# Reordering around the hand-over from the output projection to the feed-forward start: the last token tiles' modulation splits, early weight splits, and the issue order in start()

A Trainium2 kernel in Tile, reviewed for correctness before it was run.

## The reference

~~~python
import math
import jax, jax.numpy as jnp
from jax import lax
import numpy as np
D_MODEL = 1024
BATCH = 1
SEQ = 128
DEPTH = 1
DEC_BATCH = 1
DEC_SEQ = 512
PAST_LEN = 128
GRID_W = 64
N_HEADS = 8
HEAD_DIM = 64
V_DIM = 2 * HEAD_DIM
D_ATTN = N_HEADS * 2 * HEAD_DIM
N_POOL_GROUPS = 4
POOL_WINDOWS = (2, 4, 8, 16)
D_POOL = D_MODEL // 2
POOL_GROUP_DIM = D_POOL // N_POOL_GROUPS
D_FF = 2816
CONV_W = 3
ROPE_BASE = 10000.0
Q_BLOCK = 128
EPS = 1e-6
D_IN = D_POOL + 3 * D_ATTN + 2 * D_MODEL
kernel_name = "hybrid_pool_diffattn_prefix_dit_step"
def rms_norm(x, g):
    xf = x.astype(jnp.float32)
    y = xf * lax.rsqrt(jnp.mean(xf * xf, axis=-1, keepdims=True) + EPS)
    return (y * g.astype(jnp.float32)).astype(x.dtype)
def modulate(x, g, shift, scale):
    return rms_norm(x, g) * (1 + scale[:, None, :]) + shift[:, None, :]
def rope_2d(x):
    n_tok = x.shape[1]
    rows = n_tok // GRID_W
    row = jnp.repeat(jnp.arange(rows, dtype=jnp.float32), GRID_W)
    col = jnp.tile(jnp.arange(GRID_W, dtype=jnp.float32), rows)
    n_freq = HEAD_DIM // 4
    inv = ROPE_BASE ** (-jnp.arange(n_freq, dtype=jnp.float32) / n_freq)
    ang = jnp.stack([row[:, None] * inv, col[:, None] * inv], axis=1)
    cos = jnp.cos(ang)[None, :, None, None]
    sin = jnp.sin(ang)[None, :, None, None]
    xr = x.astype(jnp.float32).reshape(x.shape[:-1] + (2, 2, n_freq))
    x1 = xr[..., 0, :]
    x2 = xr[..., 1, :]
    out = jnp.stack([x1 * cos - x2 * sin, x2 * cos + x1 * sin], axis=-2)
    return out.reshape(x.shape).astype(x.dtype)
def multi_pool(u, w_pool, pool_scale):
    B, S, _ = u.shape
    ug = u.astype(jnp.float32).reshape(B, S, N_POOL_GROUPS, POOL_GROUP_DIM)
    cs = jnp.concatenate([jnp.zeros((B, 1, N_POOL_GROUPS, POOL_GROUP_DIM), jnp.float32),
                          jnp.cumsum(ug, axis=1)], axis=1)
    t = jnp.arange(S)
    outs = []
    for gi, w in enumerate(POOL_WINDOWS):
        lo = jnp.clip(t - w // 2, 0, S)
        hi = jnp.clip(t + (w - w // 2), 0, S)
        csg = cs[:, :, gi]
        s = jnp.take(csg, hi, axis=1) - jnp.take(csg, lo, axis=1)
        cnt = (hi - lo).astype(jnp.float32)[None, :, None]
        outs.append(s / cnt - ug[:, :, gi])
    pooled = jnp.stack(outs, axis=2)
    mixed = jnp.einsum('bsgc,gce->bsge', pooled, w_pool.astype(jnp.float32)).reshape(B, S, D_POOL)
    return (mixed * pool_scale.astype(jnp.float32)).astype(u.dtype)
def diff_attention(q, k, v, lam):
    B, S = q.shape[0], q.shape[1]
    nb = S // Q_BLOCK
    qb = q.reshape(B, nb, Q_BLOCK, N_HEADS, 2, HEAD_DIM).swapaxes(0, 1)
    scale = HEAD_DIM ** -0.5
    vf = v.astype(jnp.float32)
    def block(qi):
        s = jnp.einsum('bqhmd,bkhmd->bhmqk', qi, k).astype(jnp.float32) * scale
        p = jax.nn.softmax(s, axis=-1)
        a = p[:, :, 0] - lam * p[:, :, 1]
        return jnp.einsum('bhqk,bkhe->bqhe', a, vf)
    o = lax.map(block, qb)
    return o.swapaxes(0, 1).reshape(B, S, N_HEADS, V_DIM)
def dwconv3(a, w, b):
    ap = jnp.pad(a, ((0, 0), (1, 1), (0, 0)))
    return ap[:, :-2] * w[0] + ap[:, 1:-1] * w[1] + ap[:, 2:] * w[2] + b
def trunk_layer(x, mod, lam_init, w_in, w_pool, pool_scale, w_proj_a, w_proj_b, w_out,
                lam_q1, lam_k1, lam_q2, lam_k2, subln_w, norm1_w, norm2_w,
                w_ffn_in, ffn_conv_w, ffn_conv_b, w_ffn_out, ctx_k=None, ctx_v=None):
    B, S, _ = x.shape
    shift1, scale1, gate1, shift2, scale2, gate2 = jnp.split(mod, 6, axis=-1)
    h = modulate(x, norm1_w, shift1, scale1)
    proj = h @ w_in
    u, q, k, v, gates = jnp.split(
        proj, [D_POOL, D_POOL + D_ATTN, D_POOL + 2 * D_ATTN, D_POOL + 3 * D_ATTN], axis=-1)
    q = q.reshape(B, S, N_HEADS, 2, HEAD_DIM)
    k = k.reshape(B, S, N_HEADS, 2, HEAD_DIM)
    v = v.reshape(B, S, N_HEADS, V_DIM)
    y_a = multi_pool(u, w_pool, pool_scale) @ w_proj_a
    lam = (jnp.exp(jnp.sum(lam_q1.astype(jnp.float32) * lam_k1.astype(jnp.float32)))
           - jnp.exp(jnp.sum(lam_q2.astype(jnp.float32) * lam_k2.astype(jnp.float32)))
           + lam_init)
    if ctx_k is None:
        attn = diff_attention(q, k, v, lam)
    else:
        q = rope_2d(q)
        k_lat = rope_2d(k)
        k_all = jnp.concatenate([ctx_k.astype(k_lat.dtype), k_lat], axis=1)
        v_all = jnp.concatenate([ctx_v.astype(v.dtype), v], axis=1)
        attn = diff_attention(q, k_all, v_all, lam)
    o = rms_norm(attn, subln_w) * (1 - lam_init)
    y_b = o.reshape(B, S, D_ATTN).astype(x.dtype) @ w_proj_b
    g_a, g_b = jnp.split(jax.nn.sigmoid(gates), 2, axis=-1)
    x = x + gate1[:, None, :] * ((g_a * y_a + g_b * y_b) @ w_out)
    h = modulate(x, norm2_w, shift2, scale2)
    a, up = jnp.split(h @ w_ffn_in, 2, axis=-1)
    a = dwconv3(a, ffn_conv_w, ffn_conv_b)
    x = x + gate2[:, None, :] * ((jax.nn.silu(a) * up) @ w_ffn_out)
    return x, k, v
def setup_inputs(seed: int = 0) -> dict:
    key = jax.random.key(seed)
    ks = jax.random.split(key, 26)
    nrm = jax.random.normal
    f32 = jnp.float32
    return {
        "x_prompt": nrm(ks[0], (BATCH, SEQ, D_MODEL), f32),
        "x_sample": nrm(ks[1], (DEC_BATCH, DEC_SEQ, D_MODEL), f32),
        "cache_k": nrm(ks[2], (DEC_BATCH, DEPTH, PAST_LEN, N_HEADS, 2, HEAD_DIM), f32),
        "cache_v": nrm(ks[3], (DEC_BATCH, DEPTH, PAST_LEN, N_HEADS, V_DIM), f32),
        "c": nrm(ks[4], (DEC_BATCH, D_MODEL), f32),
        "c_ctx": nrm(ks[5], (D_MODEL,), f32),
        "w_ada": nrm(ks[6], (DEPTH, D_MODEL, 6 * D_MODEL), f32) * D_MODEL ** -0.5,
        "b_ada": nrm(ks[7], (DEPTH, 6 * D_MODEL), f32) * 0.01,
        "w_in": nrm(ks[8], (DEPTH, D_MODEL, D_IN), f32) * D_MODEL ** -0.5,
        "w_pool": nrm(ks[9], (DEPTH, N_POOL_GROUPS, POOL_GROUP_DIM, POOL_GROUP_DIM), f32) * POOL_GROUP_DIM ** -0.5,
        "pool_scale": 1.0 + 0.1 * nrm(ks[10], (DEPTH, D_POOL), f32),
        "w_proj_a": nrm(ks[11], (DEPTH, D_POOL, D_MODEL), f32) * D_POOL ** -0.5,
        "w_proj_b": nrm(ks[12], (DEPTH, D_ATTN, D_MODEL), f32) * D_ATTN ** -0.5,
        "w_out": nrm(ks[13], (DEPTH, D_MODEL, D_MODEL), f32) * D_MODEL ** -0.5,
        "lam_q1": nrm(ks[14], (DEPTH, HEAD_DIM), f32) * 0.1,
        "lam_k1": nrm(ks[15], (DEPTH, HEAD_DIM), f32) * 0.1,
        "lam_q2": nrm(ks[16], (DEPTH, HEAD_DIM), f32) * 0.1,
        "lam_k2": nrm(ks[17], (DEPTH, HEAD_DIM), f32) * 0.1,
        "subln_w": 1.0 + 0.1 * nrm(ks[18], (DEPTH, V_DIM), f32),
        "norm1_w": 1.0 + 0.1 * nrm(ks[19], (DEPTH, D_MODEL), f32),
        "norm2_w": 1.0 + 0.1 * nrm(ks[20], (DEPTH, D_MODEL), f32),
        "w_ffn_in": nrm(ks[21], (DEPTH, D_MODEL, 2 * D_FF), f32) * D_MODEL ** -0.5,
        "ffn_conv_w": nrm(ks[22], (DEPTH, CONV_W, D_FF), f32) * CONV_W ** -0.5,
        "ffn_conv_b": nrm(ks[23], (DEPTH, D_FF), f32) * 0.01,
        "w_ffn_out": nrm(ks[24], (DEPTH, D_FF, D_MODEL), f32) * D_FF ** -0.5,
        "final_norm_w": 1.0 + 0.1 * nrm(ks[25], (D_MODEL,), f32),
    }
def reference(x_prompt, x_sample, cache_k, cache_v, c, c_ctx, w_ada, b_ada, w_in, w_pool, pool_scale,
              w_proj_a, w_proj_b, w_out, lam_q1, lam_k1, lam_q2, lam_k2, subln_w, norm1_w, norm2_w,
              w_ffn_in, ffn_conv_w, ffn_conv_b, w_ffn_out, final_norm_w):
    xp = x_prompt
    xs = x_sample
    k_list = []
    v_list = []
    for i in range(DEPTH):
        lam_init = 0.8 - 0.6 * math.exp(-0.3 * i)
        mod_ctx = jax.nn.silu(c_ctx)[None, :] @ w_ada[i] + b_ada[i]
        mod_lat = jax.nn.silu(c) @ w_ada[i] + b_ada[i]
        layer_w = dict(w_in=w_in[i], w_pool=w_pool[i], pool_scale=pool_scale[i], w_proj_a=w_proj_a[i],
                       w_proj_b=w_proj_b[i], w_out=w_out[i], lam_q1=lam_q1[i], lam_k1=lam_k1[i],
                       lam_q2=lam_q2[i], lam_k2=lam_k2[i], subln_w=subln_w[i], norm1_w=norm1_w[i],
                       norm2_w=norm2_w[i], w_ffn_in=w_ffn_in[i], ffn_conv_w=ffn_conv_w[i],
                       ffn_conv_b=ffn_conv_b[i], w_ffn_out=w_ffn_out[i])
        xp, k_ctx, v_ctx = trunk_layer(xp, mod_ctx, lam_init, **layer_w)
        k_list.append(k_ctx)
        v_list.append(v_ctx)
        xs, _, _ = trunk_layer(xs, mod_lat, lam_init, ctx_k=cache_k[:, i], ctx_v=cache_v[:, i], **layer_w)
    y_prompt = rms_norm(xp, final_norm_w)
    y_sample = rms_norm(xs, final_norm_w)
    new_cache_k = jnp.stack(k_list, axis=1)
    new_cache_v = jnp.stack(v_list, axis=1)
    return (y_prompt, y_sample, new_cache_k, new_cache_v)
_drawn_inputs = setup_inputs
def setup_inputs(seed=0):
    import zlib
    import numpy as np
    out = dict(_drawn_inputs(seed))
    spreads = {}
    factors = {'b_ada': 3.771,
     'lam_q1': 200.0,
     'ffn_conv_b': 8.0,
     'cache_k': 3.519,
     'cache_v': 3.011,
     'lam_q2': 5.131}
    for name, (base, spread) in spreads.items():
        noise = np.random.default_rng([zlib.crc32(name.encode()), seed]).standard_normal(out[name].shape)
        drawn = base * np.exp(spread * noise) if base else spread * noise
        out[name] = __import__('jax').numpy.asarray(drawn.astype(out[name].dtype))
    for name, factor in factors.items():
        out[name] = (out[name] * factor).astype(out[name].dtype)
    return out
~~~

## The kernel before

This version passed the check below.

Parts that the change does not touch are left out, as marked.

~~~python
import math
from contextlib import ExitStack
import numpy as np
import concourse.bass as bass
import concourse.tile as tile
from concourse import mybir
from concourse._compat import with_exitstack
from concourse.masks import make_identity
F32 = mybir.dt.float32
F32R = mybir.dt.float32r
AF = mybir.ActivationFunctionType
ALU = mybir.AluOpType
AX = mybir.AxisListType
PSUM = bass.MemoryType.PSUM
P = 128
D = 1024
KD = D // P
LAT = 512
PRO = 128
TOK = LAT + PRO
HALF = TOK // 2
NT = TOK // P
NH = 8
HD = 64
NG = 4
FF = 2816
NF = FF // P
GRID_W = 64
EPS = 1e-6
LAM_INIT = 0.8 - 0.6 * math.exp(-0.3 * 0)
COL_U, COL_Q, COL_K, COL_V, COL_G = 0, 512, 1536, 2560, 3584
# ... lines 32 to 58 left out
def trunk_kernel(ctx: ExitStack, tc: tile.TileContext, a: dict, o: list):
# ... lines 60 to 76 left out
    const = ctx.enter_context(tc.tile_pool(name="const", bufs=1))
    wpool = ctx.enter_context(tc.tile_pool(name="wpool", bufs=4))
    res = ctx.enter_context(tc.tile_pool(name="res", bufs=1))
    psB = ctx.enter_context(tc.tile_pool(name="psB", bufs=2, space=PSUM))
    pairs = ExitStack()
    psS = pairs.enter_context(tc.tile_pool(name="psS", bufs=2, space=PSUM, reuse_waits="tile"))
    psP = pairs.enter_context(tc.tile_pool(name="psP", bufs=1, space=PSUM, reuse_waits="tile"))
    turn = [0]
    def bankS(name):
        return psS.tile([P, 2, 512], F32, tag="S", name=name)
    def bankP(name):
        return psP.tile([P, 2, 512], F32, tag="P", name=name)
# ... lines 89 to 91 left out
    def bank1(name):
        return psB.tile([P, 512], F32, tag="B", name=name)
# ... lines 94 to 97 left out
    def wload(src, shape, name, eng=nc.vector):
        n = shape[0] * shape[1]
        raw = wpool.tile([P, 1024], F32, tag="raw", name=f"raw_{name}", bufs=3)
        rv = raw[:, :n]
        nc.sync.dma_start(rv.rearrange("p (a b) -> p a b", a=shape[0]), src)
        hi = wpool.tile([P, 1024], F32R, tag="whi", name=f"whi_{name}")
        lo = wpool.tile([P, 1024], F32R, tag="wlo", name=f"wlo_{name}")
        nc.scalar.copy(hi[:, :n], rv)
        eng.tensor_tensor(lo[:, :n], rv, f(hi[:, :n]), ALU.subtract)
        return (hi[:, :n].rearrange("p (a b) -> p a b", a=shape[0]),
                lo[:, :n].rearrange("p (a b) -> p a b", a=shape[0]))
    def wcols(w, c0, ncol, k0, nk, name, eng=nc.vector):
        src = w[k0 * P:(k0 + nk) * P, c0:c0 + ncol].rearrange("(k p) n -> p k n", p=P)
# ... lines 111 to 147 left out
    ident = const.tile([P, P], F32, tag="ident", name="ident")
    make_identity(nc, ident)
    eps = const.tile([P, 1], F32, tag="eps", name="eps")
    nc.vector.memset(eps, EPS)
    one = const.tile([P, 1], F32, tag="one", name="one")
    nc.vector.memset(one, 1.0)
    onerow = const.tile([P, 15], F32R, tag="onerow", name="onerow")
    nc.vector.tensor_scalar(onerow, ident[:, 0:1].to_broadcast([P, 15]), 0.0, None, ALU.mult)
    nc.vector.tensor_copy(onerow[:, 7:8], one)
    ones = const.tile([P, P], F32R, tag="ones", name="ones")
    nc.vector.tensor_copy(ones, one.to_broadcast([P, P]))
    sel5 = const.tile([5, 2], F32, tag="sel5", name="sel5")
    vcol = const.tile([P, V_END], F32, tag="vcol", name="vcol")
    sc = const.tile([P, 2, KD], F32, tag="silu", name="silu")
    cst = const.tile([P, KD, 4], F32R, tag="cst", name="cst")
    rcp = const.tile([P, NG, 2, 8], F32, tag="rcp", name="rcp")
    neglam = const.tile([P, 1], F32, tag="neglam", name="neglam")
    sub8 = const.tile([P, 1], F32, tag="sub8", name="sub8")
    modc = {n: const.tile([P, KD, 2], F32, tag=n, name=n) for n in ("sc1", "sh1", "sc2", "sh2")}
    hT = [res.tile([P, KD, TOK], F32R, tag=f"r{i}", name=f"hT{i}") for i in range(2)]
# ... lines 168 to 177 left out
    def ada_acc(pool, col, hf, name, tag="acc", part=None):
        c0 = col + hf * 512
        acc = pool.tile([P, 2, 512], F32, tag=tag, name=f"acc_{name}{hf}", bufs=2)
# ... lines 181 to 183 left out
        for u in range(4):
            raw = wpool.tile([P, 2, 512], F32, tag="raw", name=f"raw_{name}{hf}{u}", bufs=3)
            nc.sync.dma_start(raw, w_ada[2 * u * P:(2 * u + 2) * P, c0:c0 + 512].rearrange("(k p) n -> p k n", p=P))
            for ki in range(2):
                for c in range(2):
                    w = sc[:, c, 2 * u + ki:2 * u + ki + 1]
                    if c and part:
                        y = pool.tile([P, 512], F32, tag=part, name=f"part_{name}{hf}{u}{ki}")
# ... lines 192 to 196 left out
    def acc_split(acc, name):
        hi = wpool.tile([P, 2, 512], F32R, tag="whi", name=f"bh_{name}")
        lo = wpool.tile([P, 2, 512], F32R, tag="wlo", name=f"bl_{name}")
        nc.scalar.copy(hi, acc)
        nc.vector.tensor_tensor(lo, acc, f(hi), ALU.subtract)
        return hi, lo
    def acc_rows(acc, i, ps):
        for n, x in enumerate(acc_split(acc, f"n2{i}")):
# ... lines 205 to 207 left out
    def rows_cols(pool, ps):
        rows = pool.tile([8, 512], F32, tag="n2rows", name="n2rows", bufs=1)
# ... lines 210 to 219 left out
    def acc_bcast(acc, dst, cols, name):
        hi, lo = acc_split(acc, name)
        for c in range(2):
            pb = bank1(f"pb_{name}{c}")
            mm(pb, ones, hi[:, c, :], True, False)
            mm(pb, ones, lo[:, c, :], False, True)
            nc.scalar.copy(dst[c][:, cols], pb)
            if c == 0:
                yield
    def rstd_of(pool, ss, name, n=1):
        r = pool.tile([P, n], F32, tag="rstd", name=f"rstd_{name}", bufs=4)
# ... lines 231 to 233 left out
    with tc.tile_pool(name="boot", bufs=1, reuse_waits="tile") as boot:
        chunks = [(which, col, q) for q in range(4) for which, col in (("sh1", 0), ("sc1", D))]
        XT_ACT = (0, 1, 2, 3)
        H_POOL = (7,)
        BOOT = ("n0 i0 n1 x0 i1 n2 x1 y0 i2 n3 x2 n4 i3 a00 y1 i4 y2 x3 a01 y3 d10 x4 d11 l10 r0 s0 l11 c0 a10 z0 u0 "
# ... lines 239 to 243 left out
        vc_ = boot.tile([16, P], F32, tag="vc", name="vc")
        vr = boot.tile([V_END - 16, P], F32, tag="vr", name="vr")
# ... lines 246 to 248 left out
        for t in range(NT):
            xn.append(boot.tile([P, D], F32, tag="xn", name=f"xn{t}", bufs=NT))
# ... lines 251 to 259 left out
        def ada_load(which, col, q):
            c0 = col + q * 256
            for u in range(2):
                r = boot.tile([P, 4, 256], F32, tag="araw", name=f"araw_{which}{q}{u}", bufs=16)
                nc.sync.dma_start(r, w_ada[4 * u * P:(4 * u + 4) * P, c0:c0 + 256].rearrange("(k p) n -> p k n", p=P))
                araw[which, q, u] = r
        def w_load(i):
            raw = wraw[i] = wpool.tile([P, 1024], F32, tag="raw", name=f"raw_first{i}", bufs=3)
# ... lines 268 to 275 left out
        for which, col, q in chunks:
            arow[which, q] = boot.tile([5, 256], F32, tag="rows", name=f"rows_{which}{q}", bufs=8)
# ... lines 278 to 283 left out
        warm = boot.tile([P, 2], F32, tag="warm", name="warm")
# ... lines 285 to 290 left out
        cck = boot.tile([P, KD, 4], F32, tag="cck", name="cck")
# ... lines 292 to 296 left out
        xT = res.tile([P, KD, TOK], F32, tag="r2", name="xT")
        SS, TURN, SPLIT, SUM, STEP, FIRST = {}, {}, {}, {}, {}, {}
        def x_square(t):
            junk = boot.tile([P, D], F32, tag="junk", name=f"junk{t}")
            SS[t] = boot.tile([P, 1], F32, tag="ss", name=f"ss{t}", bufs=NT)
# ... lines 302 to 318 left out
        def ada_hi(i):
            i, u = divmod(i, 10)
            which, _, q = chunks[i]
            if q:
                SPLIT[i, u] = [boot.tile([P, 4, 256], F32R, tag=t, name=f"{t}_{which}{q}{u}", bufs=n)
                               for t, n in (("xn", NT), ("araw", 16))]
            else:
                SPLIT[i, u] = [wpool.tile([P, 4, 256], F32R, tag=t, name=f"{t}_{which}{q}{u}") for t in ("whi", "wlo")]
# ... lines 327 to 350 left out
        SEG = (0, slice(0, LAT)), (1, slice(LAT, TOK))
# ... lines 352 to 362 left out
        def w_hi(i):
            FIRST[i] = [wpool.tile([P, KD, P], F32R, tag=t, name=f"{t}_first{i}") for t in ("whi", "wlo")]
            pin(nc.scalar.copy(FIRST[i][0].rearrange("p k n -> p (k n)"), wraw[i]))
        def w_lo(i):
            hi, lo = (x.rearrange("p k n -> p (k n)") for x in FIRST[i])
            pin(nc.gpsimd.tensor_tensor(lo, wraw[i], f(hi), ALU.subtract))
        def part(j, k):
            if k == 0:
# ... lines 371 to 384 left out
    oraw = res.tile([P, NH, TOK], F32, tag="r2", name="oraw")
    hctx = ExitStack()
    hp_ = hctx.enter_context(tc.tile_pool(name="hp", bufs=1, reuse_waits="tile", side="right"))
    PADW = 8 + LAT + 16 + PRO + 8
    U = {}
    onecol = hp_.tile([P, 79], F32R, tag="onecol", name="onecol")
    nc.vector.tensor_scalar(onecol, ident[:, 0:1].to_broadcast([P, 79]), 0.0, None, ALU.mult)
    nc.vector.tensor_copy(onecol[:, 39:40], one)
    ssq = hp_.tile([40, HALF], F32, tag="ssq", name="ssq")
    SHUF = [i ^ 16 for i in range(32)]
    KEYS = P + TOK
    PBUFS = 7
    MIX = "u0 8g n0 1g n1 2g m0 4g n2 u1 1g n3 1g m1 2g n4 1g n5 1g u2 1g m2 2g n6 1g n7 u3 1g m3 14g"
    PHASES = (
# ... lines 399 to 414 left out
    def gate_sig(j, i):
        s = tmp.tile([P, TOK], F32, tag="t1", name=f"sg{i}{j}")
# ... lines 417 to 427 left out
    def gate_steps(n):
        for _ in range(n):
            next(gate, None)
    with tc.tile_pool(name="att", bufs=2, reuse_waits="tile") as att:
        cos = hp_.tile([P, LAT], F32, tag="u2", name="cos")
        sin = hp_.tile([P, LAT], F32, tag="u3", name="sin")
        CK, CV = {}, {}
        def cache_load(kind, i):
            src, dst, n = {"ck": (cache_k, CK, 2), "cv": (cache_v, CV, 1)}[kind]
            dst[i] = att.tile([P, 256], F32, tag=kind, name=f"{kind}{i}", bufs=n)
            nc.sync.dma_start(dst[i], src[:, i * 256:(i + 1) * 256])
        def load_attention():
# ... lines 440 to 443 left out
            lamv = att.tile([P, 4, HD], F32, tag="rsh", name="lamv")
# ... lines 445 to 447 left out
            lprod = att.tile([P, 2, HD], F32, tag="ry", name="lprod")
            lsum = att.tile([P, 2], F32, tag="z", name="lsum", bufs=4)
# ... lines 450 to 455 left out
        def rope(ps, name, scale):
            sh = att.tile([P, TOK], F32, tag="rsh", name=f"rsh_{name}")[:, :LAT]
            y_ = att.tile([P, TOK], F32, tag="ry", name=f"ry_{name}")
# ... lines 459 to 469 left out
        def q_part(h, ps=None, bank=bankP):
# ... lines 471 to 475 left out
            qd = [att.tile([P, TOK], F32R, tag=f"qd{m}", name=f"qd{m}_{h}") for m in range(2)]
# ... lines 477 to 482 left out
        def MAPS(pair):
            lo, hi = slice(0, HD), slice(HD, P)
            return (lo, hi, pair[0]), (hi, lo, pair[1])
        def k_tiles(h):
            K[h] = [hp_.tile([P, KEYS], F32R, tag=f"ks{m}", name=f"ks{m}_{h}", bufs=2) for m in range(2)]
# ... lines 488 to 491 left out
        def between(h, bank=bankS):
# ... lines 493 to 502 left out
            if 0 <= h < NH:
                nk = att.tile([P, P], F32, tag="nk", name=f"nk{h}", bufs=1)
# ... lines 505 to 522 left out
        def v_part(hp):
            w = weights("v", hp)
            c0 = hp * 256
            vp = [[att.tile([P, n, 256], F32R, tag=f"v{i}{j}", name=f"v{i}{j}_{hp}", bufs=1)
# ... lines 527 to 531 left out
            for j, ts in enumerate(((0, 1), (2, 3), (4,))):
# ... lines 533 to 542 left out
                if j == 2:
                    nv = att.tile([P, 256], F32, tag="nk", name=f"nv{hp}", bufs=1)
# ... lines 545 to 555 left out
        def attend(h, t, m):
            name = f"{h}{t}"
            if m == 0:
                Z[h, t] = [att.tile([P, 2], F32, tag=x, name=f"{x}_{name}", bufs=4) for x in ("z", "nm")]
# ... lines 560 to 569 left out
            for i, s, n, bufs in maps:
                nc.vector.tensor_reduce(nm[:, i:i + 1], s, AX.XY, ALU.max, negate=True)
                p = att.tile([P, n], F32, tag=f"p{i}{n}", name=f"p{i}_{name}", bufs=bufs)
# ... lines 573 to 581 left out
        def turned(h, i):
# ... lines 583 to 590 left out
            th = att.tile([P, 2, 512], F32R, tag="th", name=f"th{h}{k0}")
            tl = att.tile([P, 2, 512], F32R, tag="tl", name=f"tl{h}{k0}")
# ... lines 593 to 601 left out
        def values(h, i):
# ... lines 603 to 618 left out
            sq = att.tile([P, TOK], F32, tag="rsh", name=f"sq{h}")
            nc.gpsimd.tensor_tensor(sq, oraw[:, h, :], oraw[:, h, :], ALU.mult)
            sh = att.tile([P, TOK], F32R, tag="th", name=f"sqh{h}")
            sl = att.tile([P, TOK], F32R, tag="tl", name=f"sql{h}")
# ... lines 623 to 627 left out
        def u_part(g):
# ... lines 629 to 631 left out
            u = hp_.tile([P, PADW], F32, tag=("ks0", "ks1", "u2", "u3")[g], name=f"u{g}", bufs=2 if g < 2 else 1)
# ... lines 633 to 637 left out
        def u_pool(g):
# ... lines 639 to 641 left out
            for i in range(g + 1):
                s2 = att.tile([P, PADW], F32, tag="rsh", name=f"s{g}{i}")
# ... lines 644 to 646 left out
            e2 = att.tile([P, 2, 2, 8], F32, tag="edge", name=f"edge{g}")
# ... lines 648 to 658 left out
        Q, K, V, Y, Z, A, TT, PO, SQ = {}, {}, {}, {}, {}, {}, {}, {}, {}
# ... lines 660 to 664 left out
        W = {}
        def weights(kind, i):
# ... lines 667 to 670 left out
            return W[kind, i]
        def each(gen):
            for _ in gen:
                pass
        queue = {"p": [], "b": []}
        def project(b, n):
            while n:
                gen = queue[b][0]
                if next(gen, gen) is gen:
                    queue[b].pop(0)
                n -= 1
# ... lines 682 to 697 left out
        QL = [[att.tile([P, TOK], F32R, tag=f"ql{i}{m}", name=f"ql{i}{m}", bufs=1) for m in range(2)] for i in range(2)]
# ... lines 699 to 707 left out
        between(-1, lambda name: bank1(name).rearrange("p (o n) -> p o n", o=1))
        each(q_part(0, P0[0]))
        each(k_part(0, P0[1]))
        each(q_part(1, P0[2]))
        pinned[0] = True
        def line_up(h):
# ... lines 714 to 730 left out
    with ExitStack() as mctx:
        mrg = mctx.enter_context(tc.tile_pool(name="mrg", bufs=1, reuse_waits="tile"))
        on = [mrg.tile([P, NH, TOK], F32R, tag=f"on{i}", name=f"on{i}") for i in range(2)]
        mix = [mrg.tile([P, NG, TOK], F32R, tag=f"mix{i}", name=f"mix{i}") for i in range(2)]
        tmp = mctx.enter_context(tc.tile_pool(name="mtmp", bufs=4, reuse_waits="tile"))
        with tc.tile_pool(name="pmix", bufs=1, reuse_waits="tile") as pmx:
            praw = wpool.tile([P, 1024], F32, tag="raw", name="pick_raw", bufs=3)
            nc.sync.dma_start(praw[:40, :], a["k_pick"])
            pick_ = wpool.tile([P, 1024], F32R, tag="whi", name="pick")
            nc.scalar.copy(pick_[:40, :], praw[:40, :])
            pick = pick_[:40, :].rearrange("p (h j) -> p h j", h=NH)
            rh = pmx.tile([40, HALF], F32R, tag="rh", name="rh")
            rl = pmx.tile([40, HALF], F32R, tag="rl", name="rl")
# ... lines 744 to 749 left out
            def head_norm(h):
                y = pmx.tile([P, TOK], F32, tag="t0", name=f"on32_{h}", bufs=2)
# ... lines 752 to 760 left out
            def u_split(g):
                ph = pmx.tile([P, 1, TOK], F32R, tag="t5", name=f"ph{g}", bufs=1)
                pl = pmx.tile([P, 1, TOK], F32R, tag="t6", name=f"plo{g}", bufs=1)
# ... lines 764 to 792 left out
        res2 = ctx.enter_context(tc.tile_pool(name="res2", bufs=1, reuse_waits="tile", side="right"))
        actx = ExitStack()
        accp = actx.enter_context(tc.tile_pool(name="accp", bufs=2, reuse_waits="tile", side="right"))
        mg = [(res, res2)[i].tile([P, KD, TOK], F32R, tag=f"r{2 + i}", name=f"mg{i}") for i in range(2)]
# ... lines 797 to 815 left out
        for j in range(KD):
            def more(n):
                for _ in range(n if j else 0):
                    next(later, None)
            ga, gb = sig[j, 0], sig[j, 1]
            wpb = wcols(w_pb, j * P, P, 0, KD, f"pb{j}")
# ... lines 822 to 842 left out
    psF = ctx.enter_context(tc.tile_pool(name="psF", bufs=6, space=PSUM, reuse_waits="tile"))
    def banks(name):
        return [psF.tile([P, 512], F32, tag="F", name=f"{name}{x}") for x in "AC"]
    tail = ctx.enter_context(tc.tile_pool(name="tail", bufs=1, reuse_waits="tile"))
    x2 = [tail.tile([P, D], F32, tag=f"x2_{t}", name=f"x2_{t}") for t in range(NT)]
    h2 = mg
    hx = [tail.tile([P, 12, HALF], F32R, tag=f"hx{i}", name=f"hx{i}") for i in range(2)]
# ... lines 850 to 855 left out
    GROUPS = ((0, 8), (8, 7), (15, 7))
    FIRST = [g[0] for g in GROUPS]
    R, S, W2, PS, PB, AV, C22, CVS, GT = {}, {}, {}, {}, {}, {}, {}, {}, {}
    pools = {}
    def load(i, u, dst=None):
        raw = R[i, u] = dst if dst is not None else wpool.tile([P, KD, P], F32, tag="raw", name=f"raw_f{'au'[u]}{i}", bufs=3)
        c0 = u * FF + i * P
        nc.sync.dma_start(raw, w_fi[:, c0:c0 + P].rearrange("(k p) n -> p k n", p=P))
    def sums(i, b, dst=None):
        ra, ru = R[i, 0], R[i, 1]
        s = S[i, b] = dst if dst is not None else pools["ffn"].tile([P, KD, P], F32, tag="s", name=f"s{b}_{i}")
# ... lines 867 to 872 left out
    def hi(i, n):
        src = {1: lambda: R[i, 0], 2: lambda: S[i, 0], 3: lambda: S[i, 1], 4: lambda: R[i, 1][:, 4:, :]}[n]()
        if n < 4:
            w = [wpool.tile([P, KD, P], F32R, tag=t, name=f"{t}_f{n}_{i}") for t in ("whi", "wlo")]
            for p, k0 in zip(((1, 2), (5, 6), (3, 7))[n - 1], (0, 4)):
                W2[i, p] = [x[:, k0:k0 + 4, :] for x in w]
        else:
            w = W2[i, 4] = [pools["ffn"].tile([P, 4, P], F32R, tag=t, name=f"{t}_{i}") for t in ("uh", "ul")]
        act.copy(w[0], src)
        LOW[i, n] = w[1], src, w[0]
    LOW = {}
    def lo(i, n, eng=dve):
        l, src, h = LOW.pop((i, n))
        step = 4 if eng is pool else l.shape[1]
        for k in range(0, l.shape[1], step):
            eng.tensor_tensor(l[:, k:k + step, :], src[:, k:k + step, :], f(h[:, k:k + step, :]), ALU.subtract)
    def hilo(i, n, eng=dve):
        hi(i, n)
        lo(i, n, eng)
    def product(i, *ps):
        for p in ps:
            if p == 1:
# ... lines 895 to 903 left out
    def copy1(i, dst=None):
        AV[i] = dst if dst is not None else pools["ffn"].tile([P, TOK], F32, tag="av", name=f"av{i}")
# ... lines 906 to 908 left out
    def copy5(i, dst=None):
        C22[i] = dst if dst is not None else pools["ffn"].tile([P, HALF], F32, tag="c22", name=f"c22_{i}")
# ... lines 911 to 917 left out
    def conv(i):
        av = AV.pop(i)
        cv = CVS[i] = pools["ffn"].tile([P, TOK], F32, tag="cv", name=f"cv{i}")
# ... lines 921 to 934 left out
    with tc.tile_pool(name="wo", bufs=1, reuse_waits="tile") as wo:
        for t in range(NT):
            nc.sync.dma_start(x2[t], x_rows(t))
        woA = [res.tile([P, 5, D], F32R, tag=f"r{i}", name=f"woA{i}") for i in range(2)]
        woB = {}
        h1 = wo.tile([P, KD, HALF], F32, tag="h1", name="h1")
        def wo_of(i, k):
            return woA[i][:, k, :] if k < 5 else woB[k][i]
        for k in range(KD):
            raw = wpool.tile([P, 1024], F32, tag="raw", name=f"raw_wo{k}", bufs=3)
            nc.sync.dma_start(raw, w_out[k * P:(k + 1) * P, :])
            if k >= 5:
                woB[k] = [(wpool, wo)[k == 5].tile([P, 1024], F32R, tag=t, name=f"{t}_wo{k}") for t in ("whi", "wlo")]
# ... lines 948 to 950 left out
        def out_steps(t, by_half=False):
            ts = slice(t * P, (t + 1) * P)
            ps = banks(f"pso{t}")
            y = Y2[t] = wo.tile([P, D], F32, tag="y", name=f"y{t}")
            ss = wo.tile([P, 2], F32, tag="ss", name=f"ss2_{t}", bufs=4)
            def half(b):
                bs = slice(b * 512, (b + 1) * 512)
                dve.tensor_tensor(y[:, bs], ps[b], g1[b][:, t // 4, :], ALU.mult)
                dve.tensor_tensor(x2[t][:, bs], x2[t][:, bs], y[:, bs], ALU.add)
                act.activation(y[:, bs], x2[t][:, bs], AF.Square, accum_out=ss[:, b:b + 1])
            order = [(k, (b,)) for b in range(2) for k in range(KD)] if by_half else [(k, (0, 1)) for k in range(KD)]
            for n, (k, bs) in enumerate(order):
                for i, (s, m) in enumerate(((0, 0), (0, 1), (1, 0))):
                    for b in bs:
                        mm(ps[b], mg[s][:, k, ts], wo_of(m, k)[:, b * 512:(b + 1) * 512],
                           k == 0 and i == 0, k == KD - 1 and i == 2)
                yield n
                if n == KD - 1 and by_half:
                    half(0)
            if not by_half:
                half(0)
            half(1)
            dve.tensor_scalar(ss[:, 0:1], ss[:, 0:1], 1.0 / D, EPS, ALU.mult, ALU.add)
            r = wo.tile([P, 1], F32, tag="rstd", name=f"rstd_n2_{t}", bufs=4)
            act.activation(r, ss[:, 1:2], AF.Sqrt, bias=ss[:, 0:1], scale=1.0 / D)
            dve.reciprocal(r, r)
            dve.tensor_scalar(y[:, :512], x2[t][:, :512], r, None, ALU.mult)
            act.activation(y[:, 512:], x2[t][:, 512:], AF.Copy, scale=r)
        def split_to(his, los, src, eng=dve):
            act.copy(his, src)
            eng.tensor_tensor(los, src, f(his), ALU.subtract)
        def modulate(t):
            c, ts, y = t // 4, slice(t * P, (t + 1) * P), Y2[t]
            h32 = h1[:, :, ts] if t < 2 else wo.tile([P, KD, P], F32, tag="h32", name=f"h32_{t}", bufs=1)
            for q in range(2):
                pt = bank1(f"pt2_{t}{q}")
                for j in range(4):
                    tr(pt[:, j * P:(j + 1) * P], y[:, (4 * q + j) * P:(4 * q + j + 1) * P])
                for j in range(4):
                    kk = 4 * q + j
                    src, s_, b_ = pt[:, j * P:(j + 1) * P], modc["sc2"][:, kk, c:c + 1], modc["sh2"][:, kk, c:c + 1]
                    if q:
                        act.activation(h32[:, kk, :], src, AF.Identity, bias=b_, scale=s_)
                    else:
                        dve.tensor_scalar(h32[:, kk, :], src, s_, b_, ALU.mult, ALU.add)
            lead = max(0, min(P, HALF - t * P))
            if lead:
                if t == 2:
                    pool.tensor_copy(h1[:, :, 2 * P:HALF], h32[:, :, :lead])
                cs = slice(t * P, t * P + lead)
                split_to(h2[0][:, :, cs], h2[1][:, :, cs], h32[:, :, :lead])
            n = P - lead
            if not n:
                return
            c0 = t * P + lead - HALF
            cs, c2 = slice(c0, c0 + n), slice(HALF + c0, HALF + c0 + n)
            b12, b22 = h32[:, :4, lead:], h32[:, 4:, lead:]
            e = wo.tile([P, 16, P], F32, tag="e", name=f"e{t}", bufs=1)
            e1, e2, e3, e4 = (e[:, 4 * i:4 * i + 4, :n] for i in range(4))
            dve.tensor_tensor(e1, b12, h1[:, :4, cs], ALU.subtract)
            dve.tensor_tensor(e2, b22, e1, ALU.subtract)
            split_to(h2[0][:, :4, c2], h2[1][:, :4, c2], e1)
            yield
            split_to(hx[0][:, :4, cs], hx[1][:, :4, cs], e2)
            split_to(h2[0][:, 4:, c2], h2[1][:, 4:, c2], b22)
            yield
            pool.tensor_tensor(e3, b22, b12, ALU.subtract)
            pool.tensor_tensor(e4, h1[:, 4:, cs], e2, ALU.subtract)
            yield
            split_to(hx[0][:, 4:, cs], hx[1][:, 4:, cs], e[:, 8:, :n], pool if t == 2 else dve)
        pinned[0] = True
        warm2 = wo.tile([P, 1], F32, tag="warm2", name="warm2")
        act.activation(warm2, g1[1][:, 1, 0:1], AF.Sqrt, bias=eps, scale=0.0)
        first = [out_steps(t) for t in range(2)]
        for g in first:
            for _ in range(4):
                next(g)
        each(first[0])
        for _ in range(4):
            next(first[1])
        each(modulate(0))
        each(first[1])
        for t in range(2, NT):
            if t == NT - 1:
                load(0, 0)
                load(1, 0)
                load(2, 0)
            for n in out_steps(t, True):
                if n == (11, 9, 9)[t - 2]:
                    rest = modulate(t - 1)
                    next(rest, None)
                    next(rest, None)
                elif n == 13 and t > 2:
                    next(rest)
                    if t == 3:
                        each(rest)
                if t == NT - 1 and n in (1, 3):
                    hilo(n // 2, 1, pool)
                elif t == NT - 1 and n == 13:
                    hi(2, 1)
        spare = [res.tile([P, 8, TOK], F32, tag=f"r{i}", name=f"spare{i}") for i in range(2)]
        def room(i, j):
            return spare[i][:, j:j + 2, :].rearrange("p j n -> p (j n)")[:, :D].rearrange("p (k n) -> p k n", n=P)
        each(rest)
        load(0, 1, room(0, 0))
        load(1, 1, room(1, 0))
        lo(2, 1, pool)
        product(0, 1, 2)
        product(1, 1)
        copy1(0, spare[0][:, 7, :])
        act.activation(warm2, eps, AF.Silu)
        add2(0)
        sums(0, 0, room(0, 2))
        rest = modulate(NT - 1)
        next(rest)
        product(2, 1)
        product(1, 2)
        hilo(0, 2)
        sums(0, 1, room(1, 2))
        next(rest)
        product(2, 2)
        product(0, 5)
        copy5(0, spare[1][:, 7, :HALF])
        product(0, 6)
        next(rest)
        hilo(0, 3)
        each(rest)
    actx.close()
    ffn = pools["ffn"] = ctx.enter_context(tc.tile_pool(name="ffn", bufs=2, reuse_waits="tile"))
    g2 = [ffn.tile([P, D], F32, tag=f"g2_{c}", name=f"g2_{c}", bufs=1) for c in range(2)]
    def gate2():
        for hf in range(2):
            for acc in ada_acc(ffn, 5 * D, hf, "g2", "s", "yr"):
                yield
            yield from acc_bcast(acc, g2, slice(hf * 512, hf * 512 + 512), f"g2{hf}")
            if hf == 0:
                yield
    sqs = ffn.tile([P, NT, 4], F32, tag="sqs", name="sqs", bufs=1)
    def finish(t, pieces):
        zs, c0 = [], 512
        for n, ps in enumerate(pieces):
            cs = slice(c0, c0 + ps.shape[-1])
            c0 = cs.stop
            y = ffn.tile([P, 512], F32, tag="yr", name=f"yr11{t}{n}")[:, :ps.shape[-1]]
            nc.vector.tensor_tensor(y, ps, g2[t // 4][:, cs], ALU.mult)
            nc.vector.tensor_tensor(x2[t][:, cs], x2[t][:, cs], y, ALU.add)
            nc.scalar.activation(ps, x2[t][:, cs], AF.Square, accum_out=sqs[:, t, 1 + n:2 + n])
            nc.vector.tensor_tensor(y, x2[t][:, cs], fws[0][:, cs], ALU.mult)
            zs.append((y, cs))
            if n < len(pieces) - 1:
                nc.vector.tensor_tensor(sqs[:, t, 0:1], sqs[:, t, 0:1], sqs[:, t, 1 + n:2 + n], ALU.add)
        n = len(pieces)
        nc.vector.tensor_scalar(sqs[:, t, 0:1], sqs[:, t, 0:1], 1.0 / D, EPS, ALU.mult, ALU.add)
        r = ffn.tile([P, 1], F32, tag="rstd", name=f"rstd_n3_{t}", bufs=4)
        nc.scalar.activation(r, sqs[:, t, n:n + 1], AF.Sqrt, bias=sqs[:, t, 0:1], scale=1.0 / D)
        nc.vector.reciprocal(r, r)
        for y, cs in zs:
            nc.vector.tensor_scalar(x2[t][:, cs], y, r, None, ALU.mult)
        nc.sync.dma_start(y_rows(t)[:, 512:], x2[t][:, 512:])
        nc.scalar.activation(x2[t][:, :512], x2[t][:, :512], AF.Copy, scale=r)
        nc.scalar.dma_start(y_rows(t)[:, :512], x2[t][:, :512])
    fws = []
    def out2_steps(g, hook):
        first, size = GROUPS[g]
        final = g == len(GROUPS) - 1
        todo, W = [], {}
        for hf in range(2):
            blocks = [[(u, min(2, size - u))] for u in range(0, size, 2)]
            if final and hf == 1:
                blocks = [[(0, 1)]] + [[(u, 2)] for u in range(1, size, 2)]
                blocks = blocks[:-3] + [sum(blocks[-3:], [])]
            todo += [(hf, blk, blk is blocks[-1]) for blk in blocks]
        def fetch(n):
            if n == len(todo):
                if not final:
                    prepare(first + size)
                return
            hf, blk, _ = todo[n]
            W[n] = {}
            for u, m in blk:
                wh, wl = wcols(w_fo, hf * 512, 512, first + u, m, f"fo{g}{hf}{u}")
                for j in range(m):
                    W[n][u + j] = wh[:, j, :], wl[:, j, :]
        if final:
            fws.append(ffn.tile([P, D], F32, tag="s", name="fw"))
            nc.gpsimd.dma_start(fws[0], a["final_norm_w"].unsqueeze(0).broadcast_to([P, D]))
        fetch(0)
        for n, (hf, blk, ends) in enumerate(todo):
            last = final and hf == 1
            hs = slice(hf * 512, hf * 512 + 512)
            if blk[0][0] == 0:
                acc = [[x] for i in range(2) for x in banks(f"acc{g}{hf}{i}")]
                order = (0, 1, 4, 2, 3)
                if last:
                    acc[3] = [bank1(f"acc{g}{hf}3")]
                    acc.append([bank1(f"acc{g}{hf}40")[:, :256],
                                psF.tile([P, 512], F32, tag="F", name=f"acc{g}{hf}41")[:, :256]])
                    order = range(NT)
                else:
                    acc.append([bank1(f"acc{g}{hf}4")])
            if not (final and hf == 1 and ends):
                fetch(n + 1)
            w = W.pop(n)
            for i, t in enumerate(order):
                ts = slice(t * P, (t + 1) * P)
                for b, ps in enumerate(acc[t]):
                    m = ps.shape[-1]
                    for j, (wh, wl) in w.items():
                        gh, gl = GT[first + j]
                        mm3(ps, gh[:, ts], gl[:, ts], wh[:, b * m:(b + 1) * m], wl[:, b * m:(b + 1) * m],
                            j == 0, j == size - 1)
                hook(hf, ends, i)
            if not ends:
                yield
                continue
            for t in order:
                if last:
                    finish(t, acc[t])
                    continue
                y = ffn.tile([P, 512], F32, tag="yr", name=f"yr{g}{hf}{t}")
                nc.vector.tensor_tensor(y, acc[t][0], g2[t // 4][:, hs], ALU.mult)
                nc.vector.tensor_tensor(x2[t][:, hs], x2[t][:, hs], y, ALU.add)
                if final:
                    y = ffn.tile([P, 512], F32, tag="yr", name=f"sq3_{t}")
                    nc.scalar.activation(y, x2[t][:, hs], AF.Square, accum_out=sqs[:, t, 0:1])
                    nc.gpsimd.tensor_tensor(x2[t][:, hs], x2[t][:, hs], fws[0][:, hs], ALU.mult)
    def prepare(i):
        load(i, 0)
        load(i, 1)
        sums(i, 0)
        hilo(i, 1)
        sums(i, 1)
        hilo(i, 2)
        hilo(i, 4)
        load(i + 1, 0)
        hilo(i, 3)
        load(i + 1, 1)
    def cycle(i, first, end):
        j, n = (i - 1 if i > first else None), (i + 1 if i < end else None)
        def do(tile, op, *args):
            if tile is not None:
                op(tile, *args)
        product(i, 1, 2)
        do(j, lambda j: product(j, 7))
        do(j, add3)
        do(j - 1 if j is not None and j > first else None, glo)
        do(j, conv)
        copy1(i)
        do(n, sums, 0)
        do(n, hi, 2)
        add2(i)
        do(j, add7)
        do(n, lo, 2)
        do(j, silu)
        do(j, glu2)
        do(n, hi, 1)
        product(i, 5)
        do(n, sums, 1)
        copy5(i)
        do(n, lo, 1)
        do(n, hi, 4)
        do(n, lo, 4)
        product(i, 6)
        if i + 2 <= end:
            load(i + 2, 0)
        copy6(i)
        do(n, hi, 3)
        do(j, lambda j: product(j, 4))
        do(j, glu1)
        do(n, lo, 3)
        product(i, 3)
        if i + 2 <= end:
            load(i + 2, 1)
    def gates_of(g):
        first, size = GROUPS[g]
        G2 = [res.tile([P, 8, TOK], F32R, tag=f"r{i}", name=f"g{g}{i}") for i in range(2)]
        for j in range(size):
            GT[first + j] = [x[:, j, :] for x in G2]
    def start():
        load(2, 1)
        sums(1, 0)
        sums(1, 1)
        copy6(0)
        hilo(1, 2)
        copy1(1)
        add2(1)
        hilo(0, 4)
        product(0, 3, 7)
        add3(0)
        conv(0)
        hi(1, 3)
        add7(0)
        lo(1, 3)
        product(1, 5, 6)
        load(3, 0)
        copy5(1)
        silu(0)
        glu2(0)
        copy6(1)
        copy1(2)
        add2(2)
        sums(2, 0)
        sums(2, 1)
        hilo(1, 4)
        hilo(2, 2)
        product(0, 4)
        load(3, 1)
        gates_of(0)
        hi(2, 3)
        glu1(0)
        lo(2, 3)
        product(1, 3, 7)
        add3(1)
        add7(1)
        glo(0)
        conv(1)
        silu(1)
        glu2(1)
        sums(3, 0)
        sums(3, 1)
        hilo(3, 1)
        product(2, 5, 6)
        copy5(2)
        hilo(3, 2)
        copy6(2)
        product(1, 4)
        glu1(1)
        hilo(2, 4)
        hilo(3, 4)
        load(4, 0)
        hilo(3, 3)
        product(2, 3)
        load(4, 1)
    later = gate2()
    for g, (first, size) in enumerate(GROUPS):
        end = first + size - 1
        if g == 0:
            start()
        else:
            gates_of(g)
        for i in range(3 if g == 0 else first, end + 1):
            cycle(i, first, end)
        add3(end)
        glo(end - 1)
        conv(end)
        silu(end)
        def hook(hf, ends, i):
            if g == 0 and (ends and i in (0, 2)):
                next(later, None)
        out2 = out2_steps(g, hook)
        next(out2)
        product(end, 7)
        add7(end)
        glu2(end)
        next(out2)
        product(end, 4)
        glu1(end)
        glo(end)
        while True:
            for _ in range(2 if g == 0 else 0):
                next(later, None)
            if next(out2, out2) is out2:
                break
_INS = ["x_prompt", "x_sample", "cache_k", "cache_v", "c", "c_ctx", "w_ada", "b_ada", "w_in", "w_pool",
        "pool_scale", "w_proj_a", "w_proj_b", "w_out", "lam_q1", "lam_k1", "lam_q2", "lam_k2", "subln_w",
        "norm1_w", "norm2_w", "w_ffn_in", "ffn_conv_w", "ffn_conv_b", "w_ffn_out", "final_norm_w"]
_OUTS = [(1, PRO, D), (1, LAT, D), (1, 1, PRO, NH, 2, HD), (1, 1, PRO, NH, P)]
def kernel(**inputs):
    import concourse.bacc as _bacc
    from concourse.bass_utils import run_bass_kernel_spmd as _run
    nc = _bacc.Bacc("TRN2", target_bir_lowering=False, num_devices=1,
                     dynamic_dma_scratch_size=4096)
    arrays, args = {}, {}
    host = {n: np.ascontiguousarray(inputs[n]) for n in _INS}
    host.update(shape_constants())
    for n, v in host.items():
        arrays[f"in_{n}_dram"] = v
        args[n] = nc.dram_tensor(f"in_{n}_dram", v.shape, mybir.dt.from_np(v.dtype), kind="ExternalInput").ap()
    outs = [nc.dram_tensor(f"out_{i}_dram", s, F32, kind="ExternalOutput").ap() for i, s in enumerate(_OUTS)]
    with tile.TileContext(nc, schedule_with_timeline_sim=True) as tc:
        trunk_kernel(tc, args, outs)
    r = _run(nc, [arrays], core_ids=[0])
    return tuple(r.results[0][f"out_{i}_dram"] for i in range(len(_OUTS)))
~~~

## The change

The change shortens the stretch where the tensor engine waits between the output projection and the first feed-forward products. The final split of token tile 3 into `hx` is not needed by the first products, so it moves behind the first two stages of `modulate(NT - 1)`, and `hilo(0, 3)` moves ahead of the products that follow. In `start()`, `product(2, 5, 6)`, `hi(3, 1)` and `copy5(2)` are issued before `silu(1)`, and `lo(3, 1)` is detached and issued later. The arithmetic is meant to stay the same; only the issue order changes.

~~~diff
--- before.py
+++ after.py
@@ -1050,9 +1050,8 @@
                     hi(2, 1)
         spare = [res.tile([P, 8, TOK], F32, tag=f"r{i}", name=f"spare{i}") for i in range(2)]
         def room(i, j):
             return spare[i][:, j:j + 2, :].rearrange("p j n -> p (j n)")[:, :D].rearrange("p (k n) -> p k n", n=P)
-        each(rest)
         load(0, 1, room(0, 0))
         load(1, 1, room(1, 0))
         lo(2, 1, pool)
         product(0, 1, 2)
@@ -1060,21 +1059,21 @@
         copy1(0, spare[0][:, 7, :])
         act.activation(warm2, eps, AF.Silu)
         add2(0)
         sums(0, 0, room(0, 2))
-        rest = modulate(NT - 1)
+        rest3, rest = rest, modulate(NT - 1)
         next(rest)
         product(2, 1)
         product(1, 2)
         hilo(0, 2)
         sums(0, 1, room(1, 2))
         next(rest)
+        each(rest3)
+        hilo(0, 3)
         product(2, 2)
         product(0, 5)
         copy5(0, spare[1][:, 7, :HALF])
         product(0, 6)
-        next(rest)
-        hilo(0, 3)
         each(rest)
     actx.close()
     ffn = pools["ffn"] = ctx.enter_context(tc.tile_pool(name="ffn", bufs=2, reuse_waits="tile"))
     g2 = [ffn.tile([P, D], F32, tag=f"g2_{c}", name=f"g2_{c}", bufs=1) for c in range(2)]
@@ -1263,15 +1262,16 @@
         add3(1)
         add7(1)
         glo(0)
         conv(1)
+        product(2, 5, 6)
+        hi(3, 1)
+        copy5(2)
         silu(1)
         glu2(1)
         sums(3, 0)
         sums(3, 1)
-        hilo(3, 1)
-        product(2, 5, 6)
-        copy5(2)
+        lo(3, 1)
         hilo(3, 2)
         copy6(2)
         product(1, 4)
         glu1(1)
~~~

## The check

The check is the build for the chip, then a run in the instruction-level simulator with its race detector on. The run must end, and the outputs must be finite and agree with the reference within bounds. The ways it can end:

A. it passes
B. a data race: two accesses to the same memory (SBUF, PSUM or DRAM) that nothing orders, a PSUM bank conflict among them
C. a semaphore race: a wait that different increments can meet, or an increment or clear that is not ordered with a wait and can change what the wait sees
D. deadlock or hang: instructions wait on each other for ever, whether the build finds the cycle, the simulator stops, or the run times out
E. NaN or inf turns up in an output or on the way
F. wrong values: finite, but they differ from the reference by more than the check allows
G. a read of memory that was never written or still holds another tile's data, or an access out of bounds
H. the build refuses the kernel: no space, an operand or instruction that the hardware rules do not allow, or a check of the builder such as low-precision accumulation
I. the chip stops the program with an error

## The review, before the run

**State of the deferred generator.** In the last loop trip (t = 4), `rest = modulate(3)` is advanced twice at n = 9 and once at n = 13. Three yields are consumed. What remains is the final `split_to(hx[0][:, 4:, cs], hx[1][:, 4:, cs], e[:, 8:, :n], pool if t == 2 else dve)`. For t = 3 this is an ACT copy and a DVE subtract, and both read the tile named `e3`.

**Tag "e" (least trusted).** `e = wo.tile([P, 16, P], F32, tag="e", name=f"e{t}", bufs=1)` has a single slot.
- Before the change, `each(rest)` issued the last two readers of `e3` before `modulate(4)` began.
- Now `next(rest)` runs `modulate(4)` first. It reaches `dve.tensor_tensor(e1, b12, h1[:, :4, cs], ALU.subtract)`, the first write of `e4`.
- A second `next(rest)` follows, and only then `each(rest3)`.
- `e4` gets the slot only when every accessor of `e3` is done, including the ACT copy and DVE subtract of `rest3`.

Whether this closes a cycle depends on engine order. The tail uses `act`, `dve` and `pool` rather than `nc.scalar` and `nc.vector`, and sets `pinned[0] = True`. It also places table warm-ups such as `act.activation(warm2, eps, AF.Silu)` by hand. This points to wrappers that keep code order per engine, but their definitions are not shown.

If they do keep order, the cycle is:
- DVE: the `e1` write of `e4` waits for the release of `e3`. That release needs the `rest3` subtract, which is later in the same DVE order.
- ACT: `act.copy(his, e1)` of `modulate(4)` waits for that blocked DVE write. The `rest3` ACT copy stands behind it.

Order on either engine alone is enough. One live tile plus one requested against one slot cannot be satisfied. If DVE and ACT are free to reorder, the `rest3` operations are ready and go first, and the version is correct. No visible line raises `bufs` or moves the last read.

**h32, one slot.** The last readers of `h32_3` are `e3 = b22 - b12` on the pool engine and the earlier splits. All are issued by the third yield, before `modulate(4)`. Safe.

**hx and the products.** `product(0, 1, 2)`, `product(1, 1)`, `product(2, 1)`, `product(1, 2)` and `product(2, 2)` appear to use the first token half. `product(0, 5)` and `product(0, 6)` should need the `e1` and `e2` splits, which the two `next(rest)` calls still issue earlier. The `hx[:, 4:]` blocks are completed by `each(rest3)` and `each(rest)` before `start()` reaches `product(0, 3, 7)`.

**whi/wlo, four slots.** The allocation order stays wo6, wo7, f1_0, f1_1, f1_2, f2_0, f3_0.
- f1_2 and f2_0 replace wo6 and wo7, whose last matmuls end with `out_steps(4)`.
- f3_0, now earlier, needs f1_0 or f1_1. `product(0, 1, 2)`, `product(1, 1)` and `product(1, 2)` already stand before it.
- `hilo(0, 3)` reads `S[0, 1]`, written by `sums(0, 1, room(1, 2))` just above.

**start().** `product(2, 5, 6)` uses the weights of `hilo(2, 2)`, issued earlier. `hi(3, 1)` reads `R[3, 0]`, loaded earlier. It needs one `whi` slot, and those of `product(1, 5, 6)` and `product(1, 3, 7)` are free. `lo(3, 1)` finds its entry in `LOW`, and `wlo` order is unchanged.

For PSUM, the order product 5, 6, then `copy5`, `silu`, `glu2` already occurs for index 1, when 0, 1 and 2 are all open. Here index 0 is closed by `glu1(0)`, so pressure is lower. The body of `product` is not shown, which leaves a small doubt.

**Numerics, shapes, initialisation.** No formula, shape or dtype changes. Each destination is still written before the products that read it.

Chances: A 0.19, B 0.02, C 0.01, D 0.72, E 0.01, F 0.02, G 0.01, H 0.02, I 0.00.

Forecast: D

## The result

The version deadlocked.

~~~text
DeadlockException: Deadlock detected!
Tile e4_6719 (needed by I-6720, InstTensorTensor from kernel.py::121) is waiting for a slot of tag 'e' of pool 'wo' (bufs=1); all of that tag's slots are held by e3_6607.
Tile raw_fa3_6897 (needed by I-6898, InstDMACopy from kernel.py::863) is waiting for a slot of tag 'raw' of pool 'wpool' (bufs=3); all of that tag's slots are held by raw_fa1_6537, raw_fa2_6539, raw_fu2_6817.
If the tiles on a line above must be live at the same time, raise bufs= for their tag or give some of them another tag.
  line 1330, in kernel: with tile.TileContext(nc, schedule_with_timeline_sim=True) as tc:
~~~

## The repair

A later version passed the same check. Against the failing version:

~~~diff
--- before.py
+++ after.py
@@ -1011,19 +1011,19 @@
             dve.tensor_tensor(e2, b22, e1, ALU.subtract)
             split_to(h2[0][:, :4, c2], h2[1][:, :4, c2], e1)
             yield
             split_to(hx[0][:, :4, cs], hx[1][:, :4, cs], e2)
             split_to(h2[0][:, 4:, c2], h2[1][:, 4:, c2], b22)
             yield
             pool.tensor_tensor(e3, b22, b12, ALU.subtract)
             pool.tensor_tensor(e4, h1[:, 4:, cs], e2, ALU.subtract)
             yield
-            split_to(hx[0][:, 4:, cs], hx[1][:, 4:, cs], e[:, 8:, :n], pool if t == 2 else dve)
+            split_to(hx[0][:, 4:, cs], hx[1][:, 4:, cs], e[:, 8:, :n], dve if t == NT - 1 else pool)
         pinned[0] = True
         warm2 = wo.tile([P, 1], F32, tag="warm2", name="warm2")
         act.activation(warm2, g1[1][:, 1, 0:1], AF.Sqrt, bias=eps, scale=0.0)
         first = [out_steps(t) for t in range(2)]
         for g in first:
             for _ in range(4):
                 next(g)
         each(first[0])
         for _ in range(4):
@@ -1034,46 +1034,45 @@
             if t == NT - 1:
                 load(0, 0)
                 load(1, 0)
                 load(2, 0)
             for n in out_steps(t, True):
                 if n == (11, 9, 9)[t - 2]:
                     rest = modulate(t - 1)
                     next(rest, None)
                     next(rest, None)
-                elif n == 13 and t > 2:
-                    next(rest)
-                    if t == 3:
-                        each(rest)
+                elif n == (15, 13, 10)[t - 2]:
+                    each(rest)
                 if t == NT - 1 and n in (1, 3):
-                    hilo(n // 2, 1, pool)
+                    hi(n // 2, 1)
+                elif t == NT - 1 and n in (2, 11):
+                    lo(n // 8, 1, pool)
                 elif t == NT - 1 and n == 13:
                     hi(2, 1)
         spare = [res.tile([P, 8, TOK], F32, tag=f"r{i}", name=f"spare{i}") for i in range(2)]
         def room(i, j):
             return spare[i][:, j:j + 2, :].rearrange("p j n -> p (j n)")[:, :D].rearrange("p (k n) -> p k n", n=P)
         load(0, 1, room(0, 0))
         load(1, 1, room(1, 0))
         lo(2, 1, pool)
         product(0, 1, 2)
         product(1, 1)
         copy1(0, spare[0][:, 7, :])
         act.activation(warm2, eps, AF.Silu)
         add2(0)
         sums(0, 0, room(0, 2))
-        rest3, rest = rest, modulate(NT - 1)
+        rest = modulate(NT - 1)
         next(rest)
         product(2, 1)
         product(1, 2)
         hilo(0, 2)
         sums(0, 1, room(1, 2))
         next(rest)
-        each(rest3)
         hilo(0, 3)
         product(2, 2)
         product(0, 5)
         copy5(0, spare[1][:, 7, :HALF])
         product(0, 6)
         each(rest)
     actx.close()
     ffn = pools["ffn"] = ctx.enter_context(tc.tile_pool(name="ffn", bufs=2, reuse_waits="tile"))
     g2 = [ffn.tile([P, D], F32, tag=f"g2_{c}", name=f"g2_{c}", bufs=1) for c in range(2)]
~~~

## Which parts matter

Each of these was run through the same check:

- only the part of the repair at lines 1020 to 1020 (from `split_to(hx[0][:, 4:, cs], hx[1][:, 4:, cs], e[:, 8:, :n], pool if t =`) of the failing version: deadlocked, as before
- only the part of the repair at lines 1043 to 1048 (from `elif n == 13 and t > 2:`) of the failing version: passed the check
- only the part of the repair at lines 1070 to 1070 (from `each(rest3)`) of the failing version: read memory that it had not written, or went out of bounds ("RuntimeError: Attempt to read data for sbuf tensor hx0_6151 (id: 735) accessed memory that's potentially conflicting with /   - on1_4126 (line 733, id: 562)")

## Why

The fault is the new place of `each(rest3)` relative to the first `next(rest)` after `rest3, rest = rest, modulate(NT - 1)`.

**Code order.**
1. In the last loop trip, t = 4, `rest = modulate(t - 1)` is `modulate(3)`. Two `next(rest, None)` calls at n = 9 and one `next(rest)` at n = 13 consume its three yields.
2. What remains is its last line, `split_to(hx[0][:, 4:, cs], hx[1][:, 4:, cs], e[:, 8:, :n], pool if t == 2 else dve)`. For t = 3 this is an `act.copy` and a `dve` subtract, and both read the tile named `e3`.
3. The first `next(rest)` on `modulate(NT - 1)` follows. Here lead = max(0, min(128, 320 − 512)) = 0 and n = 128. The first write of the tile `e4` is `dve.tensor_tensor(e1, b12, h1[:, :4, cs], ALU.subtract)`. `act.copy(his, src)` on that `e1` follows, after the write of the slice `e2`.
4. After the second `next(rest)` comes `each(rest3)`, which issues the last reads of `e3`.

The tag has one slot: `e = wo.tile([P, 16, P], F32, tag="e", name=f"e{t}", bufs=1)`. The waiter, the write of `e4`, stands earlier in the code. The reads that would end the life of the holder `e3` stand later.

On DVE the subtract that frees `e3` is behind the blocked write. On ACT the copy that frees it is behind a copy waiting for that write. The message says the same: `e4_6719`, needed by an `InstTensorTensor`, waits for a slot held by `e3_6607`.

This requires at least one of the two engines to keep code order. The wrapper that would impose it, reached at `kernel.py::121`, lies in lines left out. The runs fit that order: the inputs of the pending reads were already issued, so a free scheduler could have run them first.

**The message's second line.** `raw_fa3` belongs to `load(3, 0)` in `start()`. That call follows `sums(1, 0)` and `sums(1, 1)`, which read the holder `raw_fa1`, and all of it is later than the `e4` write. This line is a consequence. With only `each(rest3)` removed, and nothing of tag `raw` changed, the kernel got past the build.

**The repair.** Lines 1043 to 1048 alone pass. Their `elif n == (15, 13, 10)[t - 2]:` with `each(rest)` drains `modulate(3)` at n = 10 of trip t = 4. Every read of `e3` is then issued before the first write of `e4`, and the later `each(rest3)` finds an empty generator. This is a cure: all writes remain and the one slot is handed over in order. The same part also splits `hilo(n // 2, 1, pool)` into `hi` and `lo`. No run separates that, but nothing in it touches tag `e`.

Line 1020 alone still deadlocks. It moves the t = 3 subtract from DVE to the pool engine, but the ACT copy stays behind the blocked one, and the subtract needs that copy. By the code, the ACT path is enough.

Removing only line 1070 drops the pending split. The deadlock goes, but blocks 4 to 11 of `hx` for tile 3 are never written, and the simulator refuses a read of `hx0` over bytes of `on1`. The review's suspect is thereby confirmed from the other side.

The new order in `start()` and the earlier `hilo(0, 3)` remain in the passing version, so they are not the fault. A second buffer for tag `e`, if SBUF has room for 8 KiB more per partition, or `each(rest3)` before the first `next(rest)`, should also cure it (not run).

## On a chip

The build stopped, so there is no program to run and the chip never meets the fault. If the same waits were issued by hand in the same per-engine order, the engines would hang: the Trainium skill, "Debugging Trainium Hangs", lists an unsatisfiable set of dependencies or semaphore waits as a cause of kernel hangs.

## The review in hindsight

The review was right, and for the cause that the message names. The deciding step was to count the yields of `modulate(3)` ("Three yields are consumed"). It then set the first write of the new tile before the last reads of the old one against `bufs=1`: "One live tile plus one requested against one slot cannot be satisfied."

It also stated openly that the conclusion depends on per-engine code order, imposed by wrappers that are left out, and gave the visible signs for it. Its claim "Order on either engine alone is enough" is borne out for ACT by the run of line 1020 alone. The DVE side alone was not run.

One small flaw is in the wording. `e3` and `e4` stand both for the tiles and for the slices of one tile, as in "The last readers of `h32_3` are `e3 = b22 - b12`", which makes the argument harder to follow.

## What to carry to other kernels

When a generator is paused and another instance of it is started, list the tiles the paused one has still to read and compare them with what the new one writes first. If both use a tag with `bufs=1`, every remaining read should be issued before the new first write; a read left behind it on engines that keep code order can make them wait on each other. Moving one of the late reads to another engine is not enough while another late read stays behind the blocked instruction. When a deadlock message lists several tiles, look for the one where every holder's last reads come after the waiter in code; other lines may only be consequences.
